# A change to a kernel

A Trainium2 kernel in Tile for eight cores. Each change is traced through the code before it is run; then its result is given, and at the end why.

## The inputs

From the reference program:

~~~python
D_MODEL = 1024
BATCH = 1
SEQ = 512
DEPTH = 1
CHUNK = 64
Q_BLOCK = 128
D_FF = 2816
EPS = 1e-6
GLA_HEADS = 4
GLA_DK = 48
GLA_DV = 96
GLA_RANK = 16
GLA_GATE_NORM = 16.0
DIFF_HEADS = 4
DIFF_DQK = 48
DIFF_DV = 96
CONV_DIM = 256
CONV_WIDTH = 3
NUM_BUCKETS = 32
MAX_DISTANCE = 128
GLA_WIDTH = GLA_HEADS * GLA_DV
DIFF_WIDTH = DIFF_HEADS * DIFF_DV
MIX_WIDTH = GLA_WIDTH + DIFF_WIDTH + CONV_DIM
IN_SPLITS = (GLA_HEADS * GLA_DK, GLA_HEADS * GLA_DK, GLA_WIDTH, GLA_RANK, GLA_WIDTH,
             DIFF_HEADS * 2 * DIFF_DQK, DIFF_HEADS * 2 * DIFF_DQK, DIFF_WIDTH,
             CONV_DIM, CONV_DIM, CONV_DIM)
N_IN = 3088
kernel_name = "hybrid_gla_diffattn_shortconv_macaron"
_drawn_inputs = setup_float32
def setup_float32(seed: int = 0) -> dict:
    key = jax.random.key(0)
    ks = jax.random.split(key, 32)
    f32 = jnp.float32
    def nrm(i, shape, scale):
        return jax.random.normal(ks[i], shape, f32) * scale
    def gain(i, shape):
        return 1.0 + 0.02 * jax.random.normal(ks[i], shape, f32)
    L = DEPTH
    return {
        "x": nrm(0, (BATCH, SEQ, D_MODEL), 1.0),
        "ffn1_norm": gain(1, (L, D_MODEL)),
        "ffn1_gate": nrm(2, (L, D_MODEL, D_FF), D_MODEL ** -0.5),
        "ffn1_up": nrm(3, (L, D_MODEL, D_FF), D_MODEL ** -0.5),
        "ffn1_down": nrm(4, (L, D_FF, D_MODEL), D_FF ** -0.5),
        "mix_norm": gain(5, (L, D_MODEL)),
        "w_in": nrm(6, (L, D_MODEL, N_IN), D_MODEL ** -0.5),
        "gla_gk_up": nrm(7, (L, GLA_RANK, GLA_HEADS * GLA_DK), GLA_RANK ** -0.5),
        "gla_gk_bias": nrm(8, (L, GLA_HEADS * GLA_DK), 0.1),
        "gla_norm": gain(9, (L, GLA_DV)),
        "diff_lambda_q1": nrm(10, (L, DIFF_DQK), 0.1),
        "diff_lambda_k1": nrm(11, (L, DIFF_DQK), 0.1),
        "diff_lambda_q2": nrm(12, (L, DIFF_DQK), 0.1),
        "diff_lambda_k2": nrm(13, (L, DIFF_DQK), 0.1),
        "diff_subln": gain(14, (L, DIFF_DV)),
        "rel_bias": nrm(15, (NUM_BUCKETS, DIFF_HEADS), 0.5),
        "conv_w": nrm(16, (L, CONV_WIDTH, CONV_DIM), CONV_WIDTH ** -0.5),
        "w_out": nrm(17, (L, MIX_WIDTH, D_MODEL), MIX_WIDTH ** -0.5),
        "ffn2_norm": gain(18, (L, D_MODEL)),
        "ffn2_gate": nrm(19, (L, D_MODEL, D_FF), D_MODEL ** -0.5),
        "ffn2_up": nrm(20, (L, D_MODEL, D_FF), D_MODEL ** -0.5),
        "ffn2_down": nrm(21, (L, D_FF, D_MODEL), D_FF ** -0.5),
        "final_norm": gain(22, (D_MODEL,)),
    }
def setup_float32(seed=0):
    import zlib
    import numpy as np
    out = dict(_drawn_inputs(seed))
    spreads = {}
    factors = {'ffn1_norm': 4.591,
     'gla_gk_bias': 4.232,
     'gla_norm': 8.0,
     'diff_subln': 7.666,
     'ffn2_norm': 8.0,
     'final_norm': 2.822}
    for name, (base, spread) in spreads.items():
        noise = np.random.default_rng([zlib.crc32(name.encode()), seed]).standard_normal(out[name].shape)
        drawn = base * np.exp(spread * noise) if base else spread * noise
        out[name] = __import__('jax').numpy.asarray(drawn.astype(out[name].dtype))
    for name, factor in factors.items():
        out[name] = (out[name] * factor).astype(out[name].dtype)
    return out
def setup_inputs():
    return {k: jnp.asarray(v).astype(jnp.bfloat16) for k, v in setup_float32(0).items()}
~~~

## The kernel

This version passes the check below.

~~~python
from concourse import mybir
import concourse.bass as bass
from concourse.masks import make_identity
ALU = mybir.AluOpType
AF = mybir.ActivationFunctionType
BF = mybir.dt.bfloat16
F32 = mybir.dt.float32
AX = mybir.AxisListType
EPS = 1e-6
LAM_INIT = 0.8 - 0.6
FF = 352
MT = [(0, 128), (128, 128), (256, 96)]
DK = 48
SEGS = [(-511, -91, 15), (-90, -64, 14), (-63, -46, 13), (-45, -32, 12), (-31, -23, 11),
        (-22, -16, 10), (-15, -12, 9), (-11, -8, 8), (-7, -7, 7), (-6, -6, 6), (-5, -5, 5),
        (-4, -4, 4), (-3, -3, 3), (-2, -2, 2), (-1, -1, 1), (0, 0, 0), (1, 1, 17), (2, 2, 18),
        (3, 3, 19), (4, 4, 20), (5, 5, 21), (6, 6, 22), (7, 7, 23), (8, 11, 24), (12, 15, 25),
        (16, 22, 26), (23, 31, 27), (32, 45, 28), (46, 63, 29), (64, 90, 30), (91, 128, 31)]
GROUPS = [list(range(8))]
O_GQ, O_GK, O_GV, O_LR, O_GG, O_DQ, O_DK, O_DV, O_CB, O_CC, O_CH = (
    0, 192, 384, 768, 784, 1168, 1552, 1936, 2320, 2576, 2832)
def input_shard_spec():
    s = ("core_a", "core_b", "hbm")
    return {
        "ffn1_gate": (None, None, s), "ffn1_up": (None, None, s), "ffn1_down": (None, s, None),
        "ffn2_gate": (None, None, s), "ffn2_up": (None, None, s), "ffn2_down": (None, s, None),
    }
def kt(g):
    return 2 * (g % 4) + g // 4
def kernel(tc, ins, outs):
    nc = tc.nc
    pid = nc.sync.partition_id()
    hd = pid % 4
    sd = pid // 4
    out = outs[0]
    from contextlib import ExitStack
    with ExitStack() as es:
        P = es.enter_context(tc.sbuf_pool(name="persist", bufs=1))
        W = es.enter_context(tc.sbuf_pool(name="work", bufs=2))
        pA = es.enter_context(tc.psum_pool(name="pA", bufs=3))
        pY = es.enter_context(tc.psum_pool(name="pY", bufs=2))
        pS = es.enter_context(tc.psum_pool(name="pS", bufs=3))
        DR = es.enter_context(tc.tile_pool(name="dr", bufs=1, space=bass.MemoryType.DRAM))
        ld = nc.sync.dma_start
        ident = P.tile([128, 128], BF, name="ident")
        make_identity(nc, ident[:])
        epst = P.tile([128, 1], F32, name="epst")
        nc.vector.memset(epst[:], EPS)
        nc.scalar.preload_act_table_set("natural_log_exp_and_others")
        xb = []
        for i in range(4):
            xb.append(P.tile([128, 1024], BF, name=f"xb{i}"))
        for i in range(2):
            ld(out=xb[i][:], in_=ins["x"][0, i * 128:(i + 1) * 128, :])
        gl = P.tile([24, 128], BF, name="gl")
        def ldg(n, nm):
            ld(out=gl[8 * n:8 * n + 8, :], in_=ins[nm][0].rearrange("(k p) -> k p", p=128))
        ldg(0, "ffn1_norm")
        def load_gu(n, step, engs):
            wg = P.tile([128, 8, FF], BF, name=f"wg{n}")
            wu = P.tile([128, 8, FF], BF, name=f"wu{n}")
            for a in range(0, 8, step):
                for c, (w, nm) in enumerate(((wg, f"ffn{n}_gate"), (wu, f"ffn{n}_up"))):
                    src = ins[nm][0].rearrange("(k p) f -> p k f", p=128)
                    engs[c].dma_start(out=w[:, a:a + step], in_=src[:, a:a + step])
            return wg, wu
        def load_d(n):
            wd = P.tile([128, 3, 1024], BF, name=f"wd{n}")
            d = ins[f"ffn{n}_down"][0]
            ld(out=wd[:, 0:2, :], in_=d[0:256, :].rearrange("(k p) f -> p k f", p=128))
            ld(out=wd[0:96, 2, :], in_=d[256:352, :])
            return (wd,)
        W1 = load_gu(1, 4, (nc.sync, nc.sync))
        ldg(1, "mix_norm")
        ldg(2, "ffn2_norm")
        for i in range(2, 4):
            ld(out=xb[i][:], in_=ins["x"][0, i * 128:(i + 1) * 128, :])
        W1 = W1 + load_d(1)
        xr = P.tile([128, 2, 256], BF, name="xr")
        xv = ins["x"][0].rearrange("(h r) d -> r h d", h=2)
        for j in range(4):
            ld(out=xr[32 * j:32 * j + 32], in_=xv[bass.ds(pid * 32, 32), :, j * 256:j * 256 + 256])
        xres = [xr[:, hf, :] for hf in range(2)]
        wi = P.tile([128, 8, 528], BF, name="wi")
        nc.vector.memset(wi[:, :, 48:64], 0.0)
        nc.vector.memset(wi[:, :, 176:192], 0.0)
        win = ins["w_in"]
        def ldw(dst0, off, n):
            ld(out=wi[:, :, dst0:dst0 + n],
               in_=win[0, :, bass.ds(off, n)].rearrange("(k p) f -> p k f", p=128))
        tab = P.tile([1, 32], BF, name="tab")
        ld(out=tab[:], in_=ins["rel_bias"][:, bass.ds(hd, 1)].rearrange("a b -> b a"))
        ldw(256, pid * 32 + O_CB, 32)
        ldw(288, pid * 32 + O_CC, 32)
        ldw(320, pid * 32 + O_CH, 32)
        ld(out=wi[:, :, 352:368], in_=win[0, :, O_LR:O_LR + 16].rearrange("(k p) f -> p k f", p=128))
        gup = P.tile([128, 48], BF, name="gup")
        ld(out=gup[96:112, :], in_=ins["gla_gk_up"][0, :, bass.ds(hd * 48, 48)])
        gbb = P.tile([48, 1], BF, name="gbb")
        ld(out=gbb[:], in_=ins["gla_gk_bias"][0, bass.ds(hd * 48, 48)].unsqueeze(1))
        ldw(128, hd * 96 + sd * 48 + O_DQ, 48)
        ldw(192, hd * 96 + sd * 48 + O_DK, 48)
        ldw(0, hd * 48 + O_GQ, 48)
        ldw(64, hd * 48 + O_GK, 48)
        ldw(384, hd * 96 + sd * 48 + O_GV, 48)
        ldw(432, hd * 96 + O_DV, 96)
        cwb = P.tile([96, 3], BF, name="cwb")
        ld(out=cwb[64:96, :], in_=ins["conv_w"][0, :, bass.ds(pid * 32, 32)].rearrange("w c -> c w"))
        lmv = P.tile([1, 4, 48], BF, name="lmv")
        for i, nm in enumerate(("diff_lambda_q1", "diff_lambda_q2", "diff_lambda_k1", "diff_lambda_k2")):
            ld(out=lmv[:, i, :], in_=ins[nm][0:1, :])
        tps = pS.tile([128, 24], BF, name="gtp", tag="s")
        nc.tensor.transpose(tps[:], gl[:], ident[0:24, 0:24])
        gT = P.tile([128, 3, 8], F32, name="gT")
        nc.vector.tensor_copy(gT[:].rearrange("p n k -> p (n k)"), tps[:])
        def rsqrt_(dst, src, scale, n=128):
            nc.scalar.activation(dst, src, AF.Ln, bias=epst[0:n, :], scale=scale)
            nc.scalar.activation(dst, dst, AF.Exp, scale=-0.5)
        def sigm(e, gc):
            nc.scalar.activation(e, gc, AF.Exp, scale=-1.0)
            nc.scalar.activation(e, e, AF.Ln, bias=1.0)
            nc.scalar.activation(e, e, AF.Exp, scale=-1.0)
        xT = []
        for hf in range(2):
            xT.append(P.tile([128, 8, 256], BF, name=f"xT{hf}"))
        def prep(hf):
            ss = W.tile([128, 2], F32, name="ss")
            for c in range(2):
                i = 2 * hf + c
                sq = W.tile([128, 1024], BF, name="sq")
                if c == 0 or hf == 1:
                    nc.scalar.activation(sq[:], xb[i][:], AF.Square, accum_out=ss[:, c:c + 1])
                else:
                    nc.vector.scalar_tensor_tensor(sq[:], xb[i][:], 1.0, xb[i][:], ALU.mult, ALU.mult,
                                                   accum_out=ss[:, c:c + 1])
            r = W.tile([128, 2], F32, name="r0")
            rsqrt_(r[:], ss[:], 1.0 / 1024)
            dg = W.tile([128, 2, 128], BF, name="dg0")
            for c in range(2):
                nc.vector.tensor_scalar(dg[:, c, :], ident[:], r[:, c:c + 1], None, ALU.mult)
            for q in range(4):
                ps = pY.tile([128, 2, 256], F32, name="xps", tag="y")
                for k in range(2):
                    kk = 2 * q + k
                    for c in range(2):
                        nc.tensor.matmul(ps[:, k, c * 128:c * 128 + 128],
                                         xb[2 * hf + c][:, kk * 128:kk * 128 + 128],
                                         dg[:, c, :], start=True, stop=True)
                for k in range(2):
                    kk = 2 * q + k
                    if k == 0:
                        last = nc.scalar.mul(xT[hf][:, kk, :], ps[:, k, :], gT[:, 0, kk:kk + 1])
                    else:
                        nc.vector.tensor_scalar(xT[hf][:, kk, :], ps[:, k, :], gT[:, 0, kk:kk + 1], None, ALU.mult)
            return last
        lastA = prep(0)
        def ffn(n, hf, rhs, wts, kout=False):
            wg, wu, wd = wts
            h = P.tile([128, 3, 256], BF, name=f"h{n}{hf}", tag=f"h{hf}")
            def mm(gu, m, c, k, first, last):
                o, sz = MT[m]
                nc.tensor.matmul(gu[0:sz, c, :].rearrange("p (b s q) -> p b s q", b=2, s=8),
                                 (wg, wu)[c][:, k, o:o + sz], rhs(k), start=first, stop=last)
            def act(gu, m):
                o, sz = MT[m]
                gc = W.tile([128, 256], F32, name="gc")
                e = W.tile([128, 256], F32, name="sg")
                nc.vector.tensor_scalar(gc[0:sz, :], gu[0:sz, 0, :], -80.0, None, ALU.max)
                sigm(e[0:sz, :], gc[0:sz, :])
                nc.vector.scalar_tensor_tensor(gc[0:sz, :], gc[0:sz, :], 0.5, gu[0:sz, 1, :], ALU.mult, ALU.mult)
                nc.vector.tensor_tensor(h[0:sz, m, :], gc[0:sz, :], e[0:sz, :], ALU.mult)
            if kout:
                gus = [pA.tile([128, 2, 256], F32, name="gu", tag="gu") for m in range(3)]
                for k in range(4):
                    for c in range(2):
                        for m in range(3):
                            mm(gus[m], m, c, k, k + c == 0, False)
                for m in range(3):
                    for c in range(2):
                        for k in range(4, 8):
                            mm(gus[m], m, c, k, False, k + c == 8)
                    act(gus[m], m)
            else:
                for m in range(3):
                    gu = pA.tile([128, 2, 256], F32, name="gu", tag="gu")
                    for c in range(2):
                        for g in range(8):
                            mm(gu, m, c, kt(g), g == 0, g == 7)
                    act(gu, m)
            ysb = P.tile([128, 4, 2, 256], BF, name=f"ysb{n}{hf}", tag=f"ysb{hf}")
            for b in range(2):
                for ch in range(2):
                    y = pY.tile([128, 512], F32, name="y", tag="y")
                    for m, (o, sz) in enumerate(MT):
                        nc.tensor.matmul(y[:], h[0:sz, m, b * 128:b * 128 + 128],
                                         wd[0:sz, m, ch * 512:ch * 512 + 512], start=m == 0, stop=m == 2)
                    dst = ysb[:, 2 * ch:2 * ch + 2, b, :]
                    src = y[:].rearrange("p (j t) -> p j t", j=2)
                    if ch == 0:
                        nc.scalar.copy(dst, src)
                    else:
                        nc.vector.tensor_copy(dst, src)
            yo = P.tile([128, 256], BF, name=f"yo{n}{hf}")
            src = ysb[:].rearrange("p j b t -> p (j b) t")
            with tc.collective(replica_groups=GROUPS, shared_outs=[yo[:]], shared_ins=[ysb[:]],
                               sems=1, stream=f"s{hf}") as cc:
                (recv,) = cc.sems
                inc = cc.remote_dma_broadcast_einops(
                    yo[:], src, remote_sem=recv, reduce="R (S p) g t -> S (g p) t", op=ALU.add,
                    sizes={"p": 16})
                cc.wait_inc(recv, inc, acquire=[yo[:]], acquire_for_writing=[ysb[:]])
            return yo
        def stats(x, nm):
            sq = W.tile([128, 256], BF, name="sqs")
            ss = W.tile([128, 1], F32, name="sss")
            nc.vector.scalar_tensor_tensor(sq[:], x[:], 1.0, x[:], ALU.mult, ALU.mult, accum_out=ss[:])
            ps = pS.tile([128, 1], F32, name="stp", tag="s")
            nc.tensor.matmul(ps[:], blk[:].rearrange("p a b -> p (a b)"), ss[:], start=True, stop=True)
            r = W.tile([128, 1], F32, name="rs")
            rsqrt_(r[:], ps[:], 1.0)
            return r
        def norm_T(x, gi, nm):
            r = stats(x, nm)
            xn = W.tile([128, 256], BF, name="xn")
            nc.vector.tensor_scalar(xn[:], x[:], r[:], None, ALU.mult)
            ps = pS.tile([128, 2, 128], BF, name="ntp", tag="s")
            for hh in range(2):
                nc.tensor.transpose(ps[:, hh, :], xn[:, hh * 128:hh * 128 + 128], ident[:])
            msg = P.tile([128, 8, 32], BF, name="msg" + nm)
            for hh in range(2):
                nc.vector.tensor_tensor(
                    msg[:, 4 * hh:4 * hh + 4, :], ps[:, hh, :].rearrange("p (j r) -> p j r", j=4),
                    gT[:, gi, :].rearrange("p (j h) -> p h j", h=2)[:, hh, :].unsqueeze(2)
                    .broadcast_to([128, 4, 32]), ALU.mult)
            return msg
        def gather(msg, nm, hf):
            xg = P.tile([128, 8, 8, 32], BF, name="xg" + nm)
            with tc.collective(replica_groups=GROUPS, shared_outs=[xg[:]], sems=1,
                               stream=f"s{hf}") as cc:
                (recv,) = cc.sems
                inc = cc.remote_dma_broadcast_einops(xg[:], msg[:], remote_sem=recv,
                                                     repeat="R p g f -> S p g R f")
                cc.wait_inc(recv, inc, acquire=[xg[:]])
            return xg
        def rhs_nat(t):
            return lambda k: t[:, k, :].rearrange("p (s b q) -> p b s q", b=2, q=16)
        def rhs_xg(t):
            return lambda k: t[:, (k % 2) * 4 + k // 2, :, :].rearrange("p s (b q) -> p b s q", b=2)
        S = P.tile([48, 48], F32, name="S")
        nc.vector.memset(S[:], 0.0)
        kc = P.tile([48, 512], BF, name="kc")
        zb = P.tile([96, 514], F32, name="zb")
        nc.vector.memset(zb[64:96, 0:2], 0.0)
        mx = []
        for hf in range(2):
            mx.append(P.tile([96, 8, 2, 32], BF, name=f"mx{hf}"))
            nc.vector.memset(mx[hf][32:64, :, 1, :], 0.0)
        vs = []
        for hf in range(2):
            vs.append(P.tile([128, 2, 144], BF, name=f"vs{hf}"))
        def gate(msg, hf):
            ps = pS.tile([128, 96], F32, name="gps", tag="s")
            for g in range(8):
                for h in range(4):
                    nc.tensor.matmul(ps[32 * h:32 * h + 32, :], msg[:, g, :],
                                     wgt[:, kt(g), 96 * h:96 * h + 96], start=g == 0, stop=g == 7,
                                     tile_position=(0, 32 * h))
            gc = W.tile([128, 96], F32, name="gcg")
            nc.vector.tensor_scalar(gc[:], ps[:], -80.0, None, ALU.max)
            e = W.tile([128, 96], F32, name="ge")
            sigm(e[:], gc[:])
            nc.vector.tensor_tensor(gc[:], gc[:], gnb[:], ALU.mult)
            gg = W.tile([128, 96], BF, name="gg")
            nc.vector.tensor_tensor(gg[:], e[:], gc[:], ALU.mult)
            pt = pS.tile([48, 2, 128], BF, name="gtp2", tag="s")
            for s in range(2):
                nc.tensor.transpose(pt[:, s, :], gg[:, 48 * s:48 * s + 48], ident[:])
            gt = P.tile([48, 8, 32], BF, name=f"gt{hf}")
            nc.vector.tensor_copy(gt[:].rearrange("p (s h) r -> p s (h r)", s=2), pt[:])
            return gt
        def mixer(hf, xg):
            X = [xg[:, (k % 2) * 4 + k // 2, :, :].rearrange("p s r -> p (s r)") for k in range(8)]
            def proj(c0, m, nm):
                ps = pA.tile([128, 256], F32, name=nm, tag="gu")
                for g in range(8):
                    nc.tensor.matmul(ps[0:m, :], wi[:, kt(g), c0:c0 + m], X[kt(g)],
                                     start=g == 0, stop=g == 7)
                return ps
            m = mx[hf]
            p3 = proj(256, 112, "p3")
            lr = W.tile([112, 256], BF, name="lr")
            nc.scalar.copy(lr[96:112, :], p3[96:112, :])
            cv = W.tile([96, 2, 256], F32, name="cv")
            nc.scalar.copy(cv[64:96, 0, :], p3[0:32, :])
            nc.scalar.copy(cv[64:96, 1, :], p3[32:64, :])
            z0 = 2 + hf * 256
            nc.vector.tensor_tensor(zb[64:96, z0:z0 + 256], p3[64:96, :], cv[64:96, 1, :], ALU.mult)
            zp = pS.tile([48, 256], F32, name="zp", tag="s")
            nc.tensor.matmul(zp[:], gup[96:112, :], lr[96:112, :], start=True, stop=True)
            m1 = W.tile([48, 256], F32, name="m1")
            nc.vector.tensor_scalar(m1[:], zp[:], gb[:], 0.0, ALU.add, ALU.min)
            e = W.tile([48, 256], F32, name="e")
            nc.scalar.activation(e[:], zp[:], AF.Abs, bias=gb[:])
            nc.scalar.activation(e[:], e[:], AF.Exp, scale=-1.0)
            nc.scalar.activation(e[:], e[:], AF.Ln, bias=1.0)
            nc.vector.tensor_tensor(m1[:], m1[:], e[:], ALU.subtract)
            bc = W.tile([48, 256], F32, name="bc")
            nc.vector.tensor_tensor_scan(bc[:], rmask[:], m1[:], 0.0, ALU.mult, ALU.add)
            bc4 = bc[:].rearrange("p (c t) -> p c t", c=4)
            d = W.tile([48, 256], F32, name="d")
            nc.vector.tensor_tensor(d[:].rearrange("p (c t) -> p c t", c=4), bc4,
                                    bc4[:, :, 31:32].broadcast_to([48, 4, 64]), ALU.subtract)
            nc.vector.tensor_scalar(d[:], d[:], -640.0, 640.0, ALU.max, ALU.min)
            eq = W.tile([48, 256], F32, name="eq")
            nc.scalar.activation(eq[:], d[:], AF.Exp, scale=1.0 / 16)
            ek = W.tile([112, 256], F32, name="ek")
            nc.scalar.activation(ek[64:112, :], d[:], AF.Exp, scale=-1.0 / 16)
            ev = W.tile([48, 4, 2], F32, name="ev")
            nc.scalar.activation(ev[:], bc[:].rearrange("p (c a t) -> p c a t", c=4, a=2)[:, :, :, 31],
                                 AF.Exp, scale=1.0 / 16)
            p1 = proj(0, 112, "p1")
            qt = W.tile([48, 256], BF, name="qt")
            nc.vector.scalar_tensor_tensor(qt[:], p1[0:48, :], DK ** -0.5, eq[:], ALU.mult, ALU.mult)
            ktl = W.tile([48, 256], BF, name="ktl")
            nc.vector.tensor_tensor(ktl[:], p1[64:112, :], ek[64:112, :], ALU.mult)
            v = vs[hf]
            for b in range(2):
                pv = pS.tile([128, 144], F32, name="pv", tag="s")
                for g in range(8):
                    k = kt(g)
                    nc.tensor.matmul(pv[:], X[k][:, b * 128:b * 128 + 128], wi[:, k, 384:528],
                                     start=g == 0, stop=g == 7)
                nc.scalar.copy(v[:, b, :], pv[:])
            p2 = proj(128, 112, "p2")
            dq = W.tile([48, 256], BF, name="dq")
            nc.scalar.mul(dq[:], p2[0:48, :], DK ** -0.5)
            nc.vector.tensor_copy(kc[:, hf * 256:hf * 256 + 256], p2[64:112, :])
            tp = pS.tile([128, 2, 48], BF, name="tp", tag="s")
            sp = pS.tile([128, 2, 128], F32, name="sp", tag="s")
            for b in range(2):
                nc.tensor.transpose(tp[:, b, :], ktl[:, b * 128:b * 128 + 128], ident[0:48, 0:48])
                nc.tensor.matmul(sp[:, b, :], ktl[:, b * 128:b * 128 + 128], qt[:, b * 128:b * 128 + 128],
                                 start=True, stop=True)
            kr = W.tile([128, 2, 48], BF, name="kr")
            nc.vector.tensor_copy(kr[:], tp[:])
            sm = W.tile([128, 2, 128], BF, name="sm")
            nc.vector.tensor_tensor(sm[:], sp[:], gmask[:].unsqueeze(1).broadcast_to([128, 2, 128]), ALU.mult)
            kvs = W.tile([48, 4, 48], F32, name="kvs")
            elr = eq[:].rearrange("p (c t) -> p c t", c=4)[:, :, 63:64]
            for b in range(2):
                kv = [pS.tile([48, 48], F32, name=f"kv{a}", tag="s") for a in range(2)]
                for a in range(2):
                    nc.tensor.matmul(kv[a][:], kr[64 * a:64 * a + 64, b, :], v[64 * a:64 * a + 64, b, 0:48],
                                     start=True, stop=True)
                    nc.vector.tensor_scalar(kvs[:, 2 * b + a, :], kv[a][:], elr[:, 2 * b + a, :], None, ALU.mult)
            sr = W.tile([48, 4, 48], BF, name="sr")
            for c in range(4):
                nc.vector.tensor_scalar(sr[:, c, :], S[:], ev[:, c, 0:1], None, ALU.mult)
                nc.vector.scalar_tensor_tensor(S[:], S[:], ev[:, c, 1:2], kvs[:, c, :], ALU.mult, ALU.add)
            op = pS.tile([48, 256], F32, name="op", tag="s")
            for b in range(2):
                nc.tensor.matmul(op[:, b * 128:b * 128 + 128], v[:, b, 0:48], sm[:, b, :],
                                 start=True, stop=False)
                for c in range(2):
                    o = b * 128 + c * 64
                    nc.tensor.matmul(op[:, o:o + 64], sr[:, 2 * b + c, :], qt[:, o:o + 64],
                                     start=False, stop=c == 1)
            nc.vector.tensor_copy(m[0:48, :, 1, :], op[:].rearrange("p (s r) -> p s r", s=8))
            y = W.tile([96, 256], F32, name="cy")
            nc.vector.tensor_scalar(y[64:96, :], zb[64:96, z0 - 2:z0 + 254], cw[64:96, 0:1], None, ALU.mult)
            nc.vector.scalar_tensor_tensor(y[64:96, :], zb[64:96, z0 - 1:z0 + 255], cw[64:96, 1:2], y[64:96, :],
                                           ALU.mult, ALU.add)
            nc.vector.scalar_tensor_tensor(y[64:96, :], zb[64:96, z0:z0 + 256], cw[64:96, 2:3], y[64:96, :],
                                           ALU.mult, ALU.add)
            nc.vector.tensor_tensor(m[64:96, :, 1, :], y[64:96, :].rearrange("p (s r) -> p s r", s=8),
                                    cv[64:96, 0, :].rearrange("p (s r) -> p s r", s=8), ALU.mult)
            for b in range(2):
                i = 2 * hf + b
                nk = 128 * (i + 1)
                ps = pY.tile([128, 512], F32, name="sc", tag="y")
                nc.tensor.matmul(ps[:, 0:nk], dq[:, b * 128:b * 128 + 128], kc[:, 0:nk], start=True, stop=False)
                nc.tensor.matmul(ps[:, 0:nk], jrev[:], BT[:, 512 - nk:512], start=False, stop=True)
                nm = W.tile([128, 1], F32, name="nm")
                nc.vector.tensor_reduce(nm[:], ps[:, 0:nk], AX.X, ALU.max, negate=True)
                pr = W.tile([128, 512], BF, name="pr")
                l = W.tile([128, 1], F32, name="l")
                nc.scalar.activation(pr[:, 0:nk], ps[:, 0:nk], AF.Exp, bias=nm[:], accum_out=l[:])
                nc.vector.reciprocal(l[:], l[:])
                dg = W.tile([128, 128], BF, name="dg")
                nc.vector.tensor_scalar(dg[:], ident[:], l[:], sgn[:], ALU.mult, ALU.mult)
                pt = pY.tile([128, 4, 128], F32, name="pt", tag="y")
                for kb in range(i + 1):
                    nc.tensor.matmul(pt[:, kb, :], pr[:, kb * 128:kb * 128 + 128], dg[:], start=True, stop=True)
                pts = W.tile([128, 4, 128], BF, name="pts")
                if b == 0:
                    nc.scalar.copy(pts[:, 0:i + 1, :], pt[:, 0:i + 1, :])
                else:
                    nc.vector.tensor_copy(pts[:, 0:i + 1, :], pt[:, 0:i + 1, :])
                ot = pS.tile([96, 128], F32, name="ot", tag="s")
                for kb in range(i + 1):
                    nc.tensor.matmul(ot[:], vs[kb // 2][:, kb % 2, 48:144], pts[:, kb, :],
                                     start=kb == 0, stop=kb == i)
                nc.vector.tensor_copy(m[:, 4 * b:4 * b + 4, 0, :], ot[:].rearrange("p (s r) -> p s r", s=4))
            rc = P.tile([96, 8, 2, 32], BF, name=f"rc{hf}")
            with tc.collective(replica_groups=GROUPS, shared_outs=[rc[:]], sems=1, stream=f"s{hf}") as cc:
                (recv,) = cc.sems
                inc = cc.remote_dma_broadcast_einops(
                    rc[:].rearrange("p r a b -> p r (a b)"), m[:].rearrange("p r a b -> p r (a b)"),
                    remote_sem=recv, rearrange="R p S f -> S p R f")
                cc.wait_inc(recv, inc, acquire=[rc[:]])
            return rc
        def owner(hf, rc, gt, x1):
            od = W.tile([96, 4, 32], F32, name="od")
            nc.vector.tensor_tensor(od[:], rc[:, 0:4, 0, :], rc[:, 4:8, 0, :], ALU.add)
            sq = W.tile([96, 4, 32], BF, name="osq")
            nc.scalar.activation(sq[:], od[:], AF.Square)
            sg = W.tile([48, 8, 32], BF, name="osg")
            nc.scalar.activation(sg[:], rc[0:48, :, 1, :], AF.Square)
            ps = pS.tile([96, 2, 128], F32, name="ops", tag="s")
            nc.tensor.matmul(ps[:, 0, :], onest[0:96, 0:96], sq[:].rearrange("p h r -> p (h r)"),
                             start=True, stop=True)
            for s in range(2):
                nc.tensor.matmul(ps[:, 1, :], onest[0:48, 0:96],
                                 sg[:, 4 * s:4 * s + 4, :].rearrange("p h r -> p (h r)"),
                                 start=s == 0, stop=s == 1)
            r = W.tile([96, 2, 128], F32, name="or")
            rsqrt_(r[:], ps[:], 1.0 / 96, 96)
            md = W.tile([96, 4, 32], BF, name="md")
            nc.vector.scalar_tensor_tensor(md[:].rearrange("p h r -> p (h r)"),
                                           od[:].rearrange("p h r -> p (h r)"), sln[:], r[:, 0, :],
                                           ALU.mult, ALU.mult)
            og = W.tile([48, 8, 32], F32, name="og")
            nc.vector.tensor_tensor(og[:], rc[0:48, :, 1, :], gt[:], ALU.mult)
            mg = W.tile([96, 8, 32], BF, name="mg")
            nc.vector.tensor_copy(mg[:], rc[:, :, 1, :])
            for s in range(2):
                nc.vector.tensor_tensor(mg[0:48, 4 * s:4 * s + 4, :], og[:, 4 * s:4 * s + 4, :],
                                        r[0:48, 1, :].rearrange("p (h r) -> p h r", h=4), ALU.mult)
            yp = pS.tile([128, 256], F32, name="yp", tag="s")
            lst = [(md[:, h, :], wod[:, h, :]) for h in range(4)] + \
                  [(mg[:, R, :], wog[:, R, :]) for R in range(8)]
            for n, (a, w) in enumerate(lst):
                for j in range(4):
                    nc.tensor.matmul(yp[32 * j:32 * j + 32, :], a, w[:, j * 256:j * 256 + 256],
                                     start=n == 0, stop=n == len(lst) - 1, tile_position=(0, 32 * j))
            x2 = P.tile([128, 256], F32, name=f"x2{hf}")
            nc.vector.tensor_tensor(x2[:], x1[:], yp[:], ALU.add)
            return x2
        def resid(x, y, nm):
            t = P.tile([128, 256], F32, name=nm)
            nc.vector.tensor_tensor(t[:], x, y[:], ALU.add)
            return t
        def final(hf, x2, yo):
            x3 = resid(x2[:], yo, f"x3{hf}")
            r = stats(x3, "f")
            o = P.tile([128, 256], BF, name=f"fo{hf}")
            nc.vector.scalar_tensor_tensor(o[:], x3[:], r[:], gf[:], ALU.mult, ALU.mult)
            fin = P.tile([128, 8, 256], BF, name=f"fin{hf}")
            with tc.collective(replica_groups=GROUPS, shared_outs=[fin[:]], sems=1, stream=f"s{hf}") as cc:
                (recv,) = cc.sems
                inc = cc.remote_dma_broadcast_einops(fin[:], o[:], remote_sem=recv, repeat="R p f -> S p R f")
                cc.wait_inc(recv, inc, acquire=[fin[:]])
            for j in range(4):
                eng = nc.sync if j % 2 == 0 else nc.scalar
                eng.dma_start(out=out[0, hf * 256:hf * 256 + 256, j * 256:j * 256 + 256]
                              .rearrange("(R q) t -> q R t", R=8), in_=fin[32 * j:32 * j + 32])
        x1, x2, xg, gt, rc, xg2, yo = ([None] * 2 for _ in range(7))
        yo[0] = ffn(1, 0, rhs_nat(xT[0]), W1, kout=True)
        with tc.issue_after(lastA.ins):
            prep(1)
        yo[1] = ffn(1, 1, rhs_nat(xT[1]), W1)
        jrev = P.tile([128, 128], BF, name="jrev")
        nc.gpsimd.memset(jrev[:], 0.0)
        nc.gpsimd.affine_select(out=jrev[:], in_=jrev[:], compare_op=ALU.not_equal, fill=1.0,
                                base=-127, pattern=[[1, 128]], channel_multiplier=1)
        gmask = P.tile([128, 128], BF, name="gmask")
        nc.gpsimd.memset(gmask[:], 1.0)
        nc.gpsimd.affine_select(out=gmask[:], in_=gmask[:], compare_op=ALU.is_ge, fill=0.0,
                                base=0, pattern=[[1, 128]], channel_multiplier=-1)
        nc.gpsimd.memset(gmask[0:64, 64:128], 0.0)
        rmask = P.tile([48, 256], F32, name="rmask")
        nc.vector.memset(rmask[:], 1.0)
        nc.vector.memset(rmask[:].rearrange("p (c t) -> p c t", c=4)[:, :, 0:1], 0.0)
        onest = P.tile([128, 128], BF, name="onest")
        nc.vector.memset(onest[:], 1.0)
        i32 = P.tile([128, 32], F32, name="i32")
        nc.vector.tensor_reduce(i32[:], ident[:].rearrange("p (j r) -> p r j", j=4), AX.X, ALU.add)
        blk = P.tile([128, 4, 32], F32, name="blk")
        nc.vector.tensor_scalar(blk[:], i32[:].unsqueeze(1).broadcast_to([128, 4, 32]),
                                1.0 / 1024, None, ALU.mult)
        wgt = P.tile([128, 8, 384], BF, name="wgt")
        ld(out=wgt[:], in_=win[0, :, O_GG:O_GG + 384].rearrange("(k p) f -> p k f", p=128))
        gnb = P.tile([128, 96], BF, name="gnb")
        ld(out=gnb[:], in_=ins["gla_norm"][0].partition_broadcast(128))
        slb = P.tile([96, 1], BF, name="slb")
        ld(out=slb[:], in_=ins["diff_subln"][0].unsqueeze(1))
        wog = P.tile([96, 8, 1024], BF, name="wog")
        wo = ins["w_out"][0]
        for s in range(2):
            a = wo[s * 48:s * 48 + 64, :]
            ld(out=wog[0:64, 4 * s:4 * s + 4, :],
               in_=bass.AP(a.tensor, a.offset, [[1024, 64], [96 * 1024, 4], [1, 1024]]))
        ld(out=wog[64:96, :, :], in_=wo[768:1024, :].rearrange("(r p) f -> p r f", p=32))
        wod = P.tile([96, 4, 1024], BF, name="wod")
        ld(out=wod[:], in_=wo[384:768, :].rearrange("(h p) f -> p h f", p=96))
        W2 = load_gu(2, 4, (nc.sync, nc.sync)) + load_d(2)
        gf = P.tile([128, 256], BF, name="gf")
        for j in range(4):
            ld(out=gf[32 * j:32 * j + 32, :],
               in_=ins["final_norm"][j * 256:j * 256 + 256].partition_broadcast(32))
        gb = P.tile([48, 1], F32, name="gb")
        nc.vector.tensor_copy(gb[:], gbb[:])
        cw = P.tile([96, 3], F32, name="cw")
        nc.vector.tensor_copy(cw[64:96, :], cwb[64:96, :])
        sln = P.tile([96, 1], F32, name="sln")
        nc.vector.tensor_scalar(sln[:], slb[:], 1.0 - LAM_INIT, None, ALU.mult)
        lp = P.tile([1, 2, 48], F32, name="lp")
        nc.vector.tensor_tensor(lp[:], lmv[:, 0:2, :], lmv[:, 2:4, :], ALU.mult)
        l2 = P.tile([1, 2], F32, name="l2")
        nc.vector.tensor_reduce(l2[:], lp[:], AX.X, ALU.add)
        nc.scalar.activation(l2[:], l2[:], AF.Exp)
        l3 = P.tile([1, 2], F32, name="l3")
        nc.vector.memset(l3[:, 0:1], 1.0)
        nc.vector.scalar_tensor_tensor(l3[:, 1:2], l2[:, 1:2], -LAM_INIT, l2[:, 0:1], ALU.add, ALU.subtract)
        ld_d = DR.tile([1, 2], F32, name="lamd")
        ld(out=ld_d[:], in_=l3[:])
        sgn = P.tile([128, 1], F32, name="sgn")
        ld(out=sgn[:], in_=ld_d[0, bass.ds(sd, 1)].partition_broadcast(128))
        tv = P.tile([1, 640], BF, name="tv")
        for lo, hi, b in SEGS:
            n = hi - lo + 1
            nc.vector.tensor_copy(tv[:, lo + 511:lo + 511 + n], tab[:, b:b + 1].broadcast_to([1, n]))
        tvd = DR.tile([1, 640], BF, name="tvd")
        ld(out=tvd[:], in_=tv[:])
        BT = P.tile([128, 512], BF, name="BT")
        a = tvd[0:1, 0:512]
        ld(out=BT[:], in_=bass.AP(a.tensor, a.offset, [[1, 128], [1, 512]]))
        nc.vector.memset(BT[64:128, 448:512], -1e30)
        def pre(hf):
            x1[hf] = resid(xres[hf], yo[hf], f"x1{hf}")
            msg = norm_T(x1[hf], 1, f"a{hf}")
            xg[hf] = gather(msg, f"a{hf}", hf)
            return msg
        def post(hf):
            x2[hf] = owner(hf, rc[hf], gt[hf], x1[hf])
            xg2[hf] = gather(norm_T(x2[hf], 2, f"b{hf}"), f"b{hf}", hf)
        msg0 = pre(0)
        msg1 = pre(1)
        rc[0] = mixer(0, xg[0])
        gt[0] = gate(msg0, 0)
        post(0)
        rc[1] = mixer(1, xg[1])
        gt[1] = gate(msg1, 1)
        post(1)
        for hf in range(2):
            y2 = ffn(2, hf, rhs_xg(xg2[hf]), W2)
            final(hf, x2[hf], y2)
~~~

## The check

Each version is built for the chip and then run in the instruction-level simulator with its race detector on. The run must end, and the outputs must be finite and agree with the reference within bounds. A version can fail by a data race, a semaphore race, a deadlock, NaN or inf, wrong values, a read of memory that it has not written, or a refusal by the build. The simulator fills memory that was never written with NaN and refuses most reads of bytes that still belong to an earlier tile. Tile gives a tile its slot at its first write; tiles of one tag take their slots in the order in which the code first writes them, while other ready work may be reordered; a deadlock over slots is found when the kernel is built.

## Change 1, to the kernel above

~~~diff
--- before.py
+++ after.py
@@ -52,27 +52,26 @@
             xb.append(P.tile([128, 1024], BF, name=f"xb{i}"))
         for i in range(2):
             ld(out=xb[i][:], in_=ins["x"][0, i * 128:(i + 1) * 128, :])
-        gl = P.tile([24, 128], BF, name="gl")
+        gl1 = P.tile([8, 128], BF, name="gl1")
+        ld(out=gl1[:], in_=ins["ffn1_norm"][0].rearrange("(k p) -> k p", p=128))
+        gl = P.tile([16, 128], BF, name="gl")
         def ldg(n, nm):
             ld(out=gl[8 * n:8 * n + 8, :], in_=ins[nm][0].rearrange("(k p) -> k p", p=128))
-        ldg(0, "ffn1_norm")
-        def load_gu(n, step, engs):
+        def load_gu(n, step, engs, add=lambda t: None):
             wg = P.tile([128, 8, FF], BF, name=f"wg{n}")
             wu = P.tile([128, 8, FF], BF, name=f"wu{n}")
             for a in range(0, 8, step):
                 for c, (w, nm) in enumerate(((wg, f"ffn{n}_gate"), (wu, f"ffn{n}_up"))):
                     src = ins[nm][0].rearrange("(k p) f -> p k f", p=128)
-                    engs[c].dma_start(out=w[:, a:a + step], in_=src[:, a:a + step])
+                    add(engs[c].dma_start(out=w[:, a:a + step], in_=src[:, a:a + step]))
             return wg, wu
-        def load_d(n):
+        def load_d(n, add=lambda t: None):
             wd = P.tile([128, 3, 1024], BF, name=f"wd{n}")
             d = ins[f"ffn{n}_down"][0]
-            ld(out=wd[:, 0:2, :], in_=d[0:256, :].rearrange("(k p) f -> p k f", p=128))
-            ld(out=wd[0:96, 2, :], in_=d[256:352, :])
+            add(ld(out=wd[:, 0:2, :], in_=d[0:256, :].rearrange("(k p) f -> p k f", p=128)))
+            add(ld(out=wd[0:96, 2, :], in_=d[256:352, :]))
             return (wd,)
         W1 = load_gu(1, 4, (nc.sync, nc.sync))
-        ldg(1, "mix_norm")
-        ldg(2, "ffn2_norm")
         for i in range(2, 4):
             ld(out=xb[i][:], in_=ins["x"][0, i * 128:(i + 1) * 128, :])
         W1 = W1 + load_d(1)
@@ -81,13 +80,16 @@
         for j in range(4):
             ld(out=xr[32 * j:32 * j + 32], in_=xv[bass.ds(pid * 32, 32), :, j * 256:j * 256 + 256])
         xres = [xr[:, hf, :] for hf in range(2)]
+        ldg(0, "mix_norm")
+        ldg(1, "ffn2_norm")
         wi = P.tile([128, 8, 528], BF, name="wi")
         nc.vector.memset(wi[:, :, 48:64], 0.0)
         nc.vector.memset(wi[:, :, 176:192], 0.0)
         win = ins["w_in"]
+        late = []
         def ldw(dst0, off, n):
-            ld(out=wi[:, :, dst0:dst0 + n],
-               in_=win[0, :, bass.ds(off, n)].rearrange("(k p) f -> p k f", p=128))
+            late.append(ld(out=wi[:, :, dst0:dst0 + n],
+                           in_=win[0, :, bass.ds(off, n)].rearrange("(k p) f -> p k f", p=128)))
         tab = P.tile([1, 32], BF, name="tab")
         ld(out=tab[:], in_=ins["rel_bias"][:, bass.ds(hd, 1)].rearrange("a b -> b a"))
         ldw(256, pid * 32 + O_CB, 32)
@@ -98,21 +100,58 @@
         ld(out=gup[96:112, :], in_=ins["gla_gk_up"][0, :, bass.ds(hd * 48, 48)])
         gbb = P.tile([48, 1], BF, name="gbb")
         ld(out=gbb[:], in_=ins["gla_gk_bias"][0, bass.ds(hd * 48, 48)].unsqueeze(1))
-        ldw(128, hd * 96 + sd * 48 + O_DQ, 48)
-        ldw(192, hd * 96 + sd * 48 + O_DK, 48)
-        ldw(0, hd * 48 + O_GQ, 48)
-        ldw(64, hd * 48 + O_GK, 48)
-        ldw(384, hd * 96 + sd * 48 + O_GV, 48)
-        ldw(432, hd * 96 + O_DV, 96)
-        cwb = P.tile([96, 3], BF, name="cwb")
-        ld(out=cwb[64:96, :], in_=ins["conv_w"][0, :, bass.ds(pid * 32, 32)].rearrange("w c -> c w"))
         lmv = P.tile([1, 4, 48], BF, name="lmv")
         for i, nm in enumerate(("diff_lambda_q1", "diff_lambda_q2", "diff_lambda_k1", "diff_lambda_k2")):
             ld(out=lmv[:, i, :], in_=ins[nm][0:1, :])
-        tps = pS.tile([128, 24], BF, name="gtp", tag="s")
-        nc.tensor.transpose(tps[:], gl[:], ident[0:24, 0:24])
+        ldw(128, hd * 96 + sd * 48 + O_DQ, 48)
+        ldw(192, hd * 96 + sd * 48 + O_DK, 48)
+        cwb = P.tile([96, 3], BF, name="cwb")
+        wgt = P.tile([128, 8, 384], BF, name="wgt")
+        gnb = P.tile([128, 96], BF, name="gnb")
+        slb = P.tile([96, 1], BF, name="slb")
+        wog = P.tile([96, 8, 1024], BF, name="wog")
+        wod = P.tile([96, 4, 1024], BF, name="wod")
+        wo = ins["w_out"][0]
+        gf = P.tile([128, 256], BF, name="gf")
+        def late_loads(n, trig):
+            del late[:]
+            add = late.append
+            if n == 0:
+                ldw(384, hd * 96 + sd * 48 + O_GV, 48)
+                ldw(432, hd * 96 + O_DV, 96)
+                ldw(0, hd * 48 + O_GQ, 48)
+                ldw(64, hd * 48 + O_GK, 48)
+                add(ld(out=slb[:], in_=ins["diff_subln"][0].unsqueeze(1)))
+                add(ld(out=cwb[64:96, :],
+                       in_=ins["conv_w"][0, :, bass.ds(pid * 32, 32)].rearrange("w c -> c w")))
+            elif n == 1:
+                v = win[0, :, O_GG:O_GG + 384].rearrange("(k p) f -> p k f", p=128)
+                for a in range(2):
+                    add(ld(out=wgt[:, 4 * a:4 * a + 4, :], in_=v[:, 4 * a:4 * a + 4, :]))
+                add(ld(out=gnb[:], in_=ins["gla_norm"][0].partition_broadcast(128)))
+                for s in range(2):
+                    a = wo[s * 48:s * 48 + 64, :]
+                    add(ld(out=wog[0:64, 4 * s:4 * s + 4, :],
+                           in_=bass.AP(a.tensor, a.offset, [[1024, 64], [96 * 1024, 4], [1, 1024]])))
+            elif n == 2:
+                add(ld(out=wog[64:96, :, :], in_=wo[768:1024, :].rearrange("(r p) f -> p r f", p=32)))
+                add(ld(out=wod[:], in_=wo[384:768, :].rearrange("(h p) f -> p h f", p=96)))
+            else:
+                W2.extend(load_gu(2, 4, (nc.sync, nc.sync), add) + load_d(2, add))
+                for j in range(4):
+                    add(ld(out=gf[32 * j:32 * j + 32, :],
+                           in_=ins["final_norm"][j * 256:j * 256 + 256].partition_broadcast(32)))
+            for t in late:
+                tc.add_manual_dep(t.ins, trig.ins.name,
+                                  mybir.DependencyInfo(mybir.DependencyClass.Sync, mybir.DependencyReason.DATA),
+                                  reason="load behind a send")
+        W2 = []
         gT = P.tile([128, 3, 8], F32, name="gT")
-        nc.vector.tensor_copy(gT[:].rearrange("p n k -> p (n k)"), tps[:])
+        def gains(src, n0, n):
+            tps = pS.tile([128, 16], BF, name="gtp", tag="s")
+            nc.tensor.transpose(tps[:, 0:8 * n], src[:], ident[0:8 * n, 0:8 * n])
+            nc.vector.tensor_copy(gT[:, n0:n0 + n, :].rearrange("p n k -> p (n k)"), tps[:, 0:8 * n])
+        gains(gl1, 0, 1)
         def rsqrt_(dst, src, scale, n=128):
             nc.scalar.activation(dst, src, AF.Ln, bias=epst[0:n, :], scale=scale)
             nc.scalar.activation(dst, dst, AF.Exp, scale=-0.5)
@@ -153,7 +192,9 @@
                     else:
                         nc.vector.tensor_scalar(xT[hf][:, kk, :], ps[:, k, :], gT[:, 0, kk:kk + 1], None, ALU.mult)
             return last
-        lastA = prep(0)
+        prep(0)
+        prep(1)
+        trigs = {}
         def ffn(n, hf, rhs, wts, kout=False):
             wg, wu, wd = wts
             h = P.tile([128, 3, 256], BF, name=f"h{n}{hf}", tag=f"h{hf}")
@@ -187,28 +228,31 @@
                         for g in range(8):
                             mm(gu, m, c, kt(g), g == 0, g == 7)
                     act(gu, m)
-            ysb = P.tile([128, 4, 2, 256], BF, name=f"ysb{n}{hf}", tag=f"ysb{hf}")
-            for b in range(2):
+            ysb = P.tile([128, 2, 4, 256], BF, name=f"ysb{n}{hf}", tag=f"ysb{hf}")
+            rcv = P.tile([128, 8, 256], BF, name=f"rcv{n}{hf}", tag=f"rcv{hf}")
+            with tc.collective(replica_groups=GROUPS, shared_outs=[rcv[:]], sems=1, stream=f"s{hf}") as cc:
+                (recv,) = cc.sems
+                inc = 0
                 for ch in range(2):
-                    y = pY.tile([128, 512], F32, name="y", tag="y")
-                    for m, (o, sz) in enumerate(MT):
-                        nc.tensor.matmul(y[:], h[0:sz, m, b * 128:b * 128 + 128],
-                                         wd[0:sz, m, ch * 512:ch * 512 + 512], start=m == 0, stop=m == 2)
-                    dst = ysb[:, 2 * ch:2 * ch + 2, b, :]
-                    src = y[:].rearrange("p (j t) -> p j t", j=2)
-                    if ch == 0:
-                        nc.scalar.copy(dst, src)
-                    else:
-                        nc.vector.tensor_copy(dst, src)
-            yo = P.tile([128, 256], BF, name=f"yo{n}{hf}")
-            src = ysb[:].rearrange("p j b t -> p (j b) t")
-            with tc.collective(replica_groups=GROUPS, shared_outs=[yo[:]], shared_ins=[ysb[:]],
-                               sems=1, stream=f"s{hf}") as cc:
-                (recv,) = cc.sems
-                inc = cc.remote_dma_broadcast_einops(
-                    yo[:], src, remote_sem=recv, reduce="R (S p) g t -> S (g p) t", op=ALU.add,
-                    sizes={"p": 16})
-                cc.wait_inc(recv, inc, acquire=[yo[:]], acquire_for_writing=[ysb[:]])
+                    for b in range(2):
+                        y = pY.tile([128, 512], F32, name="y", tag="y")
+                        for m, (o, sz) in enumerate(MT):
+                            nc.tensor.matmul(y[:], h[0:sz, m, b * 128:b * 128 + 128],
+                                             wd[0:sz, m, ch * 512:ch * 512 + 512], start=m == 0, stop=m == 2)
+                        dst = ysb[:, ch].rearrange("p (j b) t -> p b j t", b=2)[:, b]
+                        src = y[:].rearrange("p (j t) -> p j t", j=2)
+                        if b == 0:
+                            nc.scalar.copy(dst, src)
+                        else:
+                            nc.vector.tensor_copy(dst, src)
+                    inc += cc.remote_dma_broadcast_einops(
+                        rcv[64 * ch:64 * ch + 64], ysb[:, ch], remote_sem=recv,
+                        rearrange="R (S p) g t -> S (g p) R t", sizes={"p": 16})
+                cc.wait_inc(recv, inc, acquire=[rcv[:]])
+            trigs[n, hf] = cc.last_trigger
+            yo = pS.tile([128, 256], F32, name="yo", tag="s")
+            for R in range(8):
+                nc.tensor.matmul(yo[:], ident[:], rcv[:, R, :], start=R == 0, stop=R == 7)
             return yo
         def stats(x, nm):
             sq = W.tile([128, 256], BF, name="sqs")
@@ -241,6 +285,7 @@
                 inc = cc.remote_dma_broadcast_einops(xg[:], msg[:], remote_sem=recv,
                                                      repeat="R p g f -> S p g R f")
                 cc.wait_inc(recv, inc, acquire=[xg[:]])
+            trigs[nm] = cc.last_trigger
             return xg
         def rhs_nat(t):
             return lambda k: t[:, k, :].rearrange("p (s b q) -> p b s q", b=2, q=16)
@@ -455,7 +500,7 @@
             r = stats(x3, "f")
             o = P.tile([128, 256], BF, name=f"fo{hf}")
             nc.vector.scalar_tensor_tensor(o[:], x3[:], r[:], gf[:], ALU.mult, ALU.mult)
-            fin = P.tile([128, 8, 256], BF, name=f"fin{hf}")
+            fin = P.tile([128, 8, 256], BF, name=f"fin{hf}", tag=f"rcv{hf}")
             with tc.collective(replica_groups=GROUPS, shared_outs=[fin[:]], sems=1, stream=f"s{hf}") as cc:
                 (recv,) = cc.sems
                 inc = cc.remote_dma_broadcast_einops(fin[:], o[:], remote_sem=recv, repeat="R p f -> S p R f")
@@ -466,8 +511,8 @@
                               .rearrange("(R q) t -> q R t", R=8), in_=fin[32 * j:32 * j + 32])
         x1, x2, xg, gt, rc, xg2, yo = ([None] * 2 for _ in range(7))
         yo[0] = ffn(1, 0, rhs_nat(xT[0]), W1, kout=True)
-        with tc.issue_after(lastA.ins):
-            prep(1)
+        gains(gl, 1, 2)
+        late_loads(0, trigs[1, 0])
         yo[1] = ffn(1, 1, rhs_nat(xT[1]), W1)
         jrev = P.tile([128, 128], BF, name="jrev")
         nc.gpsimd.memset(jrev[:], 0.0)
@@ -488,26 +533,6 @@
         blk = P.tile([128, 4, 32], F32, name="blk")
         nc.vector.tensor_scalar(blk[:], i32[:].unsqueeze(1).broadcast_to([128, 4, 32]),
                                 1.0 / 1024, None, ALU.mult)
-        wgt = P.tile([128, 8, 384], BF, name="wgt")
-        ld(out=wgt[:], in_=win[0, :, O_GG:O_GG + 384].rearrange("(k p) f -> p k f", p=128))
-        gnb = P.tile([128, 96], BF, name="gnb")
-        ld(out=gnb[:], in_=ins["gla_norm"][0].partition_broadcast(128))
-        slb = P.tile([96, 1], BF, name="slb")
-        ld(out=slb[:], in_=ins["diff_subln"][0].unsqueeze(1))
-        wog = P.tile([96, 8, 1024], BF, name="wog")
-        wo = ins["w_out"][0]
-        for s in range(2):
-            a = wo[s * 48:s * 48 + 64, :]
-            ld(out=wog[0:64, 4 * s:4 * s + 4, :],
-               in_=bass.AP(a.tensor, a.offset, [[1024, 64], [96 * 1024, 4], [1, 1024]]))
-        ld(out=wog[64:96, :, :], in_=wo[768:1024, :].rearrange("(r p) f -> p r f", p=32))
-        wod = P.tile([96, 4, 1024], BF, name="wod")
-        ld(out=wod[:], in_=wo[384:768, :].rearrange("(h p) f -> p h f", p=96))
-        W2 = load_gu(2, 4, (nc.sync, nc.sync)) + load_d(2)
-        gf = P.tile([128, 256], BF, name="gf")
-        for j in range(4):
-            ld(out=gf[32 * j:32 * j + 32, :],
-               in_=ins["final_norm"][j * 256:j * 256 + 256].partition_broadcast(32))
         gb = P.tile([48, 1], F32, name="gb")
         nc.vector.tensor_copy(gb[:], gbb[:])
         cw = P.tile([96, 3], F32, name="cw")
@@ -545,7 +570,10 @@
             x2[hf] = owner(hf, rc[hf], gt[hf], x1[hf])
             xg2[hf] = gather(norm_T(x2[hf], 2, f"b{hf}"), f"b{hf}", hf)
         msg0 = pre(0)
+        late_loads(1, trigs["a0"])
+        late_loads(2, trigs[1, 1])
         msg1 = pre(1)
+        late_loads(3, trigs["a1"])
         rc[0] = mixer(0, xg[0])
         gt[0] = gate(msg0, 0)
         post(0)
~~~

### Trace

1. Hunks in order.
 - `gl` [24,128] splits into `gl1` [8,128] and `gl` [16,128]; the load helpers gain `add`.
 - The mix and ffn2 gain loads move after `xr`; `ldw` collects its loads in `late`.
 - `late_loads(n, trig)` takes over the loads of part of `wi`, `cwb`, `slb`, `wgt`, `gnb`, `wog`, `wod`, `W2` and `gf`, each with a manual dependence on a trigger.
 - `gains` makes `gT` in two parts, using pS tag "s".
 - `prep(1)` moves before the first `ffn`, and `issue_after` goes.
 - `ffn` replaces the reducing send by two rearranging sends into `rcv` (tag `rcv{hf}`) on one semaphore, and eight identity matmuls into a PSUM tile `yo` (pS "s"). `shared_ins` and `acquire_for_writing` go.
 - `fin` takes tag `rcv{hf}`.

2. Gains. `gains(gl1, 0, 1)` transposes [8,128] with `ident[0:8, 0:8]` into `tps[:, 0:8]`, then copies to `gT[:, 0:1, :]`. `gains(gl, 1, 2)` gives 16 columns into `gT[:, 1:3, :]`. Row 8n of the new `gl` holds mix for n=0 and ffn2 for n=1, so `gT` index 1 is mix and 2 is ffn2, as `norm_T(x, 1, ...)` and `norm_T(x, 2, ...)` expect. `prep` reads only index 0, written before it. Both parts precede their readers.

3. Moved loads: is anything read before its load in the code?
 - `late_loads(0, ...)` comes before `ffn(1,1)`. The reads of `cwb` (into `cw`) and `slb` (into `sln`) come after, and the four `wi` pieces (columns 384:432, 432:528, 0:48, 64:112) are first read in `mixer`.
 - `late_loads(1)` fills `wgt` k 0:4 and 4:8, `gnb`, and `wog[0:64]` slots 0:4 and 4:8. `late_loads(2)` fills `wog[64:96]` and `wod`. Both precede `mixer`, `gate` and `owner`.
 - `late_loads(3)` extends the list `W2` to three entries (wg, wu, wd) and loads four blocks of `gf`; `ffn(2, ...)` and `final` come last.
 - Column gaps 48:64 and 176:192 keep their memsets, and 256:368 and the DQ/DK pieces stay early.
 `del late[:]` empties the same list object whose `append` is then bound, so early loads get no dependence. Every byte has a writer first.

4. The manual dependences. Could a load on the sync queue wait for a trigger that itself waits for a later sync load? `trigs[1,0]`, `trigs["a0"]`, `trigs[1,1]` and `trigs["a1"]` are all set before the call that uses them. The a0 trigger needs `x1[0]`, `xr`, `gT` and `blk`; none comes from a late load. The a1 trigger likewise needs nothing from `W2` or `gf`. Even read the other way (trigger after load), the loads go to unshared tiles and need no trigger, so no cycle forms. All eight cores run the same order, so a trigger waiting for a peer's readiness does not meet a reversed order there. The body of `last_trigger` is not printed.

5. Send layout. `ysb` is [128, 2, 4, 256]; `ysb[:, ch]` is [128,4,256]. `dst` takes (j b) with b=2 and picks b, giving [128,2,256], the shape of `src`. For ch=0, b=0: g slots 0 and 2. For ch=1, b=1: slots 1 and 3 of the second half. All eight [128,256] pieces get written. The einops "R (S p) g t -> S (g p) R t" with p=16 has S=8, g=4, hence 64 partitions by 8 by 256, equal to `rcv[64*ch:64*ch + 64]`. Partition 64ch + 32j + 16b + p equals the old (2ch+j)·32 + 16b + p. The residual `xr` layout of 32 rows per column block still matches.

6. One semaphore for two sends. `inc +=` sums both counts and `wait_inc(recv, inc, acquire=[rcv[:]])` waits for the total only. The Trainium skill's DMA page warns that an intermediate value on a shared semaphore does not say which bytes landed; here no intermediate value is waited on, so the full total covers both halves of `rcv`.

7. The sum. `yo` [128,256] fp32 is 1 KiB, within one bank. Eight matmuls, start at R=0 and stop at R=7, bf16 identity and bf16 `rcv[:, R, :]`. The PSUM page's rule that the first matmul of a group clears the bits is met, and no other group is in that bank while the tile lives. The result is an fp32 sum of bf16 partials, no worse than before. `resid` reads one PSUM input and one SBUF input on VectorE, which is legal.

8. Slots of tag "s", bufs=3. First writes in order: gtp, yo0, gtp, yo1, stp(0), ntp(0), stp(1), ntp(1). yo0 and yo1 hold two slots; the third gtp is freed by its VectorE copy. stp(0) takes that slot after `resid` of yo0 makes x1, which needs only yo0 and `xr`. yo0 is then free for ntp(0). yo1 waits for peers' ffn(1,1) sends, which need no pS tile beyond those already served. In the second ffn: yo, `resid`, stp, then yo, `resid`, stp; two live at most. The slots always drain.

9. `rcv{hf}` slot: rcv1, rcv2, fin, each 8·256·2 = 4096 B. Can a peer overwrite rcv1 before its matmuls read it? `shared_outs=[rcv[:]]` gives the collective the tile, so readiness toward peers follows the slot's release by the `yo` matmuls. Independently, rcv2's sends come after peers received this core's xg2, which depends on x1 and so on `yo`. For fin, a peer needs only its own `yo` before sending, so this case rests on the readiness handshake for `shared_outs`, with rcv2's matmul readers as the release condition.

10. `ysb{hf}` reuse, the removed `acquire_for_writing=[ysb[:]]`. Could ffn(2,hf) overwrite `ysb` while ffn(1,hf)'s send still reads it? The n=2 write needs `h`, which needs `xg2[hf]` received from every core. Each core sends that only after `wait_inc` on its full rcv1, which includes this core's data landed. So the reads ended first, by a chain through semaphores. Peers now receive pushes into `rcv`, so no accumulation touches the source.

11. Compute inside the `with tc.collective` block: y matmuls and copies write `ysb` before the send of that half, an ordinary dependence on that tile. pY has two slots, drained by alternating ScalarE and VectorE copies. How the context treats plain instructions inside it is not printed.

12. Space: fin's two 4 KiB tiles now share with rcv, four 512 B `yo` tiles leave SBUF, `gl1` adds 256 B. Growth is nil. PSUM stays 3+2+3 = 8 banks. `prep(1)` early uses the two-slot W tags and pY in order, with xb[2], xb[3] loaded.

13. No fault is established. The riskiest access is the peers' write of `fin` into the slot of rcv2; `shared_outs=[fin[:]]` with its readiness handshake closes it, and the `ysb` reuse is closed by the receive chain of step 10. The remaining doubt lies in the unprinted collective and manual-dependence code. The forecast is a pass.

Verdict before the run: it passes the check (chance of passing: 77 in 100).

### Result

The version passed the check.

## Why change 1 passed

A near version read memory that it had not written, or went out of bounds:

~~~text
concourse.bass_interp.WorkerFailure: Worker process crashed during simulation: 1 (exit code 1), 2 (exit code 1), 3 (exit code 1), 4 (exit code 1), 5 (exit code 1), 6 (exit code 1), 7 (exit code 1), 8 (exit code 1)
Worker 1 raised RuntimeError: Attempt to read data for sbuf tensor slb_171 (id: 26) accessed memory that's uninitialized
(The other workers' errors are in this exception's `raised`, and on stderr.)
~~~

From that version to this one:

~~~diff
--- before.py
+++ after.py
@@ -122,4 +122,5 @@
                 ldw(0, hd * 48 + O_GQ, 48)
                 ldw(64, hd * 48 + O_GK, 48)
+                add(ld(out=slb[:], in_=ins["diff_subln"][0].unsqueeze(1)))
                 add(ld(out=cwb[64:96, :],
                        in_=ins["conv_w"][0, :, bass.ds(pid * 32, 32)].rearrange("w c -> c w")))
@@ -129,5 +130,4 @@
                     add(ld(out=wgt[:, 4 * a:4 * a + 4, :], in_=v[:, 4 * a:4 * a + 4, :]))
                 add(ld(out=gnb[:], in_=ins["gla_norm"][0].partition_broadcast(128)))
-                add(ld(out=slb[:], in_=ins["diff_subln"][0].unsqueeze(1)))
                 for s in range(2):
                     a = wo[s * 48:s * 48 + 64, :]
~~~

The change moves loads into `late_loads`, whose position in the code decides whether a read finds its writer. The tightest place is `slb`. `nc.vector.tensor_scalar(sln[:], slb[:], 1.0 - LAM_INIT, ...)` stands after `yo[1] = ffn(1, 1, ...)` and before `msg0 = pre(0)`.

In this version the load of `slb` is in branch `n == 0`, called as `late_loads(0, trigs[1, 0])` before `ffn(1, 1, ...)`, so the read depends on it.

In the near version the same load sat in branch `n == 1`. `late_loads(1, trigs["a0"])` is called after `pre(0)`, later in the code than the read. The read then had no earlier writer to wait for. Its message fits: `Attempt to read data for sbuf tensor slb_171 ... uninitialized`. The moved line is the whole difference.

The original kernel was protected because its `slb` load stood before the `sln` line in the code. The rule, that a reader waits only for writers traced before it, comes from the code order together with the message. `cwb` is read just as early and sits in branch `n == 0` too. The other late tiles are first read in `mixer`, `gate`, `owner`, the second `ffn` or `final`.

The trace in hindsight. The forecast was right. Step 3 decided it: it places the reads of `cwb` and `slb` after `late_loads(0, ...)`.

Step 8 says "the third gtp"; there are two `gtp` tiles, and the one meant is the second, third in the tag's order.

Step 6 says that `wait_inc` waits, and step 10 says peers send "only after `wait_inc`"; that call only declares the count (two pushes, 16 each, 32). The `yo` matmuls, which read `rcv`, wait for it, and the chain still closes.

Step 1 calls the old reduction a send, and step 10 ends as if an accumulation had touched the source. A broadcast with `reduce=` is a read: each core pulled its slice from the `ysb` of all eight cores, and the old `acquire_for_writing=[ysb[:]]` held the rewrite of `ysb` until the peers had read it. With pushes no peer reads `ysb`.

Steps 4, 9 and 11 rested partly on unprinted collective code. The pass settles for the simulator the doubts over the `fin` slot, the trigger dependences and compute inside the collective block; the chip was not run.

To carry over. When loads are moved into helpers called later, list for each loaded tile its first reader in code order, small setup copies such as `sln` included, and check that the call stands before that reader.
